# A change to a kernel

A Trainium2 kernel in raw Bass. Each change is traced through the code before it is run; then its result is given, and at the end why.

## The inputs

From the reference program:

~~~python
D_MODEL = 1024
BATCH = 1
SEQ = 256
DEPTH = 2
D_MIX = D_MODEL
DIFF_WIDTH = D_MIX // 2
DSA_WIDTH = D_MIX - DIFF_WIDTH
DIFF_HEADS = 4
DIFF_V_DIM = DIFF_WIDTH // DIFF_HEADS
DIFF_QK_DIM = DIFF_V_DIM // 2
DSA_HEADS = 4
DSA_HEAD_DIM = DSA_WIDTH // DSA_HEADS
IDX_HEADS = 8
IDX_DIM = 64
INDEX_TOPK = 256
ROPE_THETA = 500000.0
ROPE_FRACTION = 4
Q_BLOCK = 128
NORM_EPS = 1e-6
SUBLN_EPS = 1e-5
LN_EPS = 1e-6
SPLIT_SIZES = (
    DIFF_WIDTH, DIFF_WIDTH, DIFF_WIDTH, DIFF_WIDTH,
    DSA_WIDTH, DSA_WIDTH, DSA_WIDTH, DSA_WIDTH,
    IDX_HEADS * IDX_DIM, IDX_DIM, IDX_HEADS,
)
N_IN = sum(SPLIT_SIZES)
SPLIT_OFFSETS = [int(o) for o in np.cumsum(SPLIT_SIZES)[:-1]]
kernel_name = 'hybrid_diffattn_dsa_parallel_heads'
_drawn_inputs = setup_inputs
def setup_inputs(seed: int = 0) -> dict:
    key = jax.random.key(seed)
    ks = jax.random.split(key, 14)
    nrm = jax.random.normal
    f32 = jnp.float32
    return {
        'x': nrm(ks[0], (BATCH, SEQ, D_MODEL), f32),
        'positions': jnp.arange(SEQ, dtype=jnp.int32),
        'pre_norm_w': 1.0 + 0.02 * nrm(ks[1], (DEPTH, D_MODEL), f32),
        'post_norm_w': 1.0 + 0.02 * nrm(ks[2], (DEPTH, D_MODEL), f32),
        'w_in': nrm(ks[3], (DEPTH, D_MODEL, N_IN), f32) * D_MODEL ** -0.5,
        'w_out': nrm(ks[4], (DEPTH, D_MIX, D_MODEL), f32) * D_MIX ** -0.5,
        'lambda_q1': 0.1 * nrm(ks[5], (DEPTH, DIFF_QK_DIM), f32),
        'lambda_k1': 0.1 * nrm(ks[6], (DEPTH, DIFF_QK_DIM), f32),
        'lambda_q2': 0.1 * nrm(ks[7], (DEPTH, DIFF_QK_DIM), f32),
        'lambda_k2': 0.1 * nrm(ks[8], (DEPTH, DIFF_QK_DIM), f32),
        'diff_subln_w': 1.0 + 0.02 * nrm(ks[9], (DEPTH, DIFF_V_DIM), f32),
        'idx_k_norm_w': 1.0 + 0.02 * nrm(ks[10], (DEPTH, IDX_DIM), f32),
        'idx_k_norm_b': 0.02 * nrm(ks[11], (DEPTH, IDX_DIM), f32),
    }
def setup_inputs(seed=0):
    import zlib
    import numpy as np
    out = dict(_drawn_inputs(seed))
    spreads = {}
    factors = {}
    for name, (base, spread) in spreads.items():
        noise = np.random.default_rng([zlib.crc32(name.encode()), seed]).standard_normal(out[name].shape)
        drawn = base * np.exp(spread * noise) if base else spread * noise
        out[name] = __import__('jax').numpy.asarray(drawn.astype(out[name].dtype))
    for name, factor in factors.items():
        out[name] = (out[name] * factor).astype(out[name].dtype)
    return out
~~~

## The kernel

This version passes the check below. Parts that the changes do not touch are left out, as marked.

~~~python
from contextlib import ExitStack
import numpy as np
import concourse.bass as bass
from concourse import mybir
F32 = mybir.dt.float32
F32R = mybir.dt.float32r
I32 = mybir.dt.int32
ALU = mybir.AluOpType
ACT = mybir.ActivationFunctionType
AX = mybir.AxisListType
P = 128
DEPTH = 2
SEQ = 256
D_MODEL = 1024
WIDTH = 512
HEADS = 4
E = WIDTH // HEADS
DIFF_QK = E // 2
IDX_HEADS = 8
IDX_DIM = WIDTH // IDX_HEADS
N_IN = 9 * WIDTH + IDX_DIM + IDX_HEADS
TOPK = min(256, SEQ // 4)
ROPE_THETA = 500000.0
ROPE_FRACTION = 4
NORM_EPS, SUBLN_EPS, LN_EPS = 1e-6, 1e-5, 1e-6
BLOCKS = SEQ // P
KT = D_MODEL // P
FIRST_TILES = 2
SINGLE = 4
SPLIT = WIDTH // 2
CUTS = (slice(0, WIDTH), slice(WIDTH, D_MODEL))
LAST_CUTS = (slice(0, WIDTH), slice(WIDTH, WIDTH + SPLIT), slice(WIDTH + SPLIT, D_MODEL))
WARM_UP = 7
HALF = KT // 2
FREQ_AT = DEPTH * KT + DEPTH + BLOCKS
NEG = -1e30
TAKEN = -3e38
TAKEN_ABOVE = -2e38
IQ, MIXED, DG, SG, DQ, DK, SQ, SK, DV, SV = range(10)
PARTS = (8, 9, 3, 7, 0, 1, 4, 5, 2, 6)
TAIL_N = IDX_DIM + IDX_HEADS
CUT = (TAIL_N + WIDTH) // 2
WIDTHS = [CUT if c in (MIXED, DG) else WIDTH for c in range(10)]
CHUNKS = len(WIDTHS)
assert sum(WIDTHS) == N_IN
IN_UNITS = 2 * CHUNKS
UNITS = IN_UNITS + 4
GROUPS = BLOCKS * CHUNKS
RING = 4
assert UNITS % RING == 0
REST = [(c, b) for c in range(2, CHUNKS) for b in range(BLOCKS)]
def order(layer):
    return ([(0, 0), (0, 1), (1, 0), (1, 1)] if layer == 0 else [(0, 0), (1, 0), (0, 1), (1, 1)]) + REST
def place(layer, chunk, b):
    return order(layer).index((chunk, b))
HD = DIFF_QK // ROPE_FRACTION // 2
HS = E // ROPE_FRACTION // 2
NF = HD + HS
PRE_N = FREQ_AT + NF
XT_N = PRE_N + KT * SEQ
ROW = dict(lq1=DIFF_QK, lk1=DIFF_QK, lq2=DIFF_QK, lk2=DIFF_QK, ik_w=IDX_DIM, ik_b=IDX_DIM,
           post=D_MODEL, lam_init=1, one_minus=1)
AT = {}
for _name, _n in ROW.items():
    AT[_name] = (sum(ROW[x] for x in AT), sum(ROW[x] for x in AT) + _n)
ROW_N = sum(ROW.values())
T_IK, T_PD0, T_PD1A, T_SK, T_PD1B = 4, 5, 6, 7, 9
T_MD0, T_MS0, T_MS1 = 10, 11, 12
T_USES = 13
DKS, PS0, MD1S, PS1 = range(3, 7)
LANES = 32
SQUARES = P // LANES
S_IDX, S_DIFF0, S_DIFF1, S_DSA0, S_DSA1 = 0, 6, 8, 12, 13
S_USES = 15
SCORES_IN_O = (2, 3, 8, 9)
SCORES_IN_S = tuple(j for j in range(S_USES) if j not in SCORES_IN_O)
class Count:
    def __init__(self, sem, per_layer, before=0):
        self.sem, self.per_layer, self.before = sem, per_layer, before
    def at(self, layer, n):
        return layer * self.per_layer + (self.before + n)
def build_trunk(nc, x, x_t, rows, w_in, w_out, scratch, out):
    ctx = ExitStack()
    with ctx:
        def sb(name, shape, dt=F32):
            return ctx.enter_context(nc.sbuf_tensor(name, shape, dt))
        def pb(name, shape, dt=F32):
            return ctx.enter_context(nc.psum_tensor(name, shape, dt))
        def sem(name):
            return ctx.enter_context(nc.semaphore(name))
        def count(name, per_layer, before=0):
            return Count(sem(name), per_layer, before)
        raw = sb("w_raw", [P, RING, HALF, WIDTH])
        w_hi = sb("w_hi", [P, RING, HALF, WIDTH], F32R)
# ... lines 95 to 111 left out
        skT = iqT[:, :, :, :].rearrange("p b f t -> p (b f t)").rearrange("p (f s) -> p f s", f=HEADS)
        xt = sb("xt_pbuf", [P, XT_N])
        pbuf = xt[:, PRE_N:XT_N].rearrange("p (a n) -> p a n", n=WIDTH)
        pT = sb("pT", [P, 3, WIDTH])
        mixn = sb("mixn", [P, 2, WIDTH])
# ... lines 117 to 140 left out
        squares = mixn[:, :, :].rearrange("p b n -> p (b n)")
        mix_buf, mix_turned = (sqT[:, i, :, :].rearrange("p f t -> p (f t)") for i in range(2))
        prob_buf = {PS0: dkT[:, 0:2, :].rearrange("p f t -> p (f t)"), PS1: dqT[:, :, :, :].rearrange("p b f t -> p (b f t)")}
        A = [pb("bank_a0", [P, WIDTH]), pb("bank_a1", [P, WIDTH])]
        S = [pb("bank_s0", [P, WIDTH]), pb("bank_s1", [P, WIDTH])]
        T = [pb("bank_t0", [P, WIDTH]), pb("bank_t1", [P, WIDTH])]
        O = [pb("bank_o0", [P, WIDTH]), pb("bank_o1", [P, WIDTH])]
        def score_bank(j):
            return O[j % 2] if j in SCORES_IN_O else S[j % 2]
        Y = [A, S]
# ... lines 151 to 172 left out
        out_landed = sem("out_landed")
        t_filled = count("t_filled", T_USES, -T_IK)
        t_drained = count("t_drained", T_USES, -T_IK)
        s_filled = count("s_filled", S_USES)
        s_freed = count("s_freed", S_USES)
        exps_done = count("exps_done", S_USES - S_DIFF0)
        idx_used = count("idx_used", S_DIFF0)
        o_filled = count("o_filled", 4)
        o_squared = count("o_squared", 2)
        x_squared = count("x_squared", 2)
        y_squared = count("y_squared", 2 * BLOCKS)
        mean_ready = count("mean_ready", 2)
        rx_ready = count("rx_ready", 2)
        ry_ready = count("ry_ready", 2)
        ro_ready = count("ro_ready", 2)
        ik_var = count("ik_var", 1)
        ik_rstd = count("ik_rstd", 1)
        ik_ready = count("ik_ready", 1)
        h_hi_done = count("h_hi_done", 4, -4)
        h_lo_done = count("h_lo_done", 4, -4)
        rope_done = count("rope_done", 5)
        iq_filled, iq_copied = sem("iq_filled"), sem("iq_copied")
        iq_squares, iq_landed = sem("iq_squares"), sem("iq_landed")
        dk_squares, dk_put, dk_landed = count("dk_squares", 1), count("dk_put", 16 * SQUARES), count("dk_landed", 16 * BLOCKS)
        dq_squares, sq_squares = count("dq_squares", 1), count("sq_squares", 1)
        iq_put = sem("iq_put")
        dq_put, sq_put = count("dq_put", 16 * SQUARES), count("sq_put", 16 * SQUARES)
        dq_landed, sq_landed = count("dq_landed", 16), count("sq_landed", 16)
        rq_ready = count("rq_ready", BLOCKS)
        prob_squares = count("prob_squares", 2)
        prob_put = {n: count(f"prob_put{n}", 16 * SQUARES) for n in (PS0, PS1)}
        prob_landed = {n: count(f"prob_landed{n}", 16) for n in (PS0, PS1)}
        mix_squares, mix_put, mix_landed = count("mix_squares", 1), count("mix_put", 16 * SQUARES), count("mix_landed", 16)
        mix_split = count("mix_split", 1)
        subln_ready = count("subln_ready", 1)
        combined = count("combined", 3)
        mixn_ready = count("mixn_ready", 4, 2)
        lam_summed = count("lam_summed", 1)
        lam_exped = count("lam_exped", 1)
        y_split = sem("y_split")
# ... lines 213 to 222 left out
        def chunk_width(u):
            return WIDTHS[u // 2] if u < IN_UNITS else WIDTH
        def unit(ring, u):
            return ring[:, u % RING, :, 0:chunk_width(u)]
        def weights(layer, u):
            if u < IN_UNITS:
                width = WIDTHS[u // 2]
                k0, c0, w = u % 2 * HALF * P, sum(WIDTHS[:u // 2]), w_in
            else:
                width = WIDTH
                k0, c0, w = (u - IN_UNITS) // 2 * HALF * P, (u - IN_UNITS) % 2 * WIDTH, w_out
            return w[layer, k0:k0 + HALF * P, c0:c0 + width].rearrange("(k p) n -> p k n", p=P)
        def param(name):
            a, b = AT[name]
            return prm[:, a:b]
        def bank_of(layer, g):
            if layer == 0 and g in (2, 3):
                return S[g - 2]
            if layer == 0 and g in (4, 5):
                return O[g - 4]
            return A[g % 2]
# ... lines 244 to 246 left out
        def x_at(k):
            return PRE_N + k * SEQ
        def tile(ring, k):
            return ring[:, 0, k:k + 1, :]
        def corner(ring, c):
            return ring[:, 0, 0, c * SPLIT:(c + 1) * SPLIT]
        def piece(ring, u, i):
            return ring[:, u, FIRST_TILES * i:FIRST_TILES * (i + 1), :]
# ... lines 255 to 258 left out
        def _(sp):
            cuts = [0, x_at(1)] + [x_at(FIRST_TILES * q) for q in range(1, 4)] + [XT_N]
            def put(n, buf, written):
                for i in range(SQUARES):
                    to = scratch[n].rearrange("(j r) a (i c) -> i r a j c", j=SQUARES, i=SQUARES)[i]
                    sp.dma_start(to, buf[i * LANES:(i + 1) * LANES, :].rearrange("r (a j c) -> r a j c", j=SQUARES, c=LANES)).then_inc(written, 16)
            def put_probs(layer, n):
                sp.wait_ge(prob_squares.sem, prob_squares.at(layer, 1 if n == PS0 else 2))
                put(n, prob_buf[n], prob_put[n].sem)
            def get_probs(layer, n):
                sp.wait_ge(prob_put[n].sem, prob_put[n].at(layer, 16 * SQUARES))
                sp.wait_ge(o_filled.sem, o_filled.at(layer, 1 if n == PS0 else 2))
                dst = pT[:, 0, :] if n == PS0 else pT[:, 1:3, :].rearrange("p s n -> p (s n)")
                sp.dma_start(dst, scratch[n].rearrange("p a t -> p (a t)")).then_inc(prob_landed[n].sem, 16)
            def get(n, dst, landed):
                sp.dma_start(dst[:, :, :, :].rearrange("p b f t -> p (b f) t"), scratch[n]).then_inc(landed, 16)
            def turned(i):
                sp.dma_start(xt[:, cuts[i]:cuts[i + 1]], x_t[:, cuts[i]:cuts[i + 1]]).then_inc(xt_landed[i], 16)
            def first_tile(k, landed):
                sp.dma_start(tile(raw, k), weights(0, 0)[:, k:k + 1, :]).then_inc(landed, 16)
# ... lines 279 to 292 left out
            for layer in range(DEPTH):
                for u in range(UNITS - RING):
                    if layer and u == 8:
                        sp.wait_ge(iq_squares, 1)
                        put(0, squares, iq_put)
                        sp.wait_ge(iq_put, 16 * SQUARES)
                        get(0, iqT, iq_landed)
                    if u == 13:
                        sp.wait_ge(dq_squares.sem, dq_squares.at(layer, 1))
                        put(1, squares, dq_put.sem)
                    if u == 14:
                        sp.wait_ge(dq_put.sem, dq_put.at(layer, 16 * SQUARES))
                        get(1, dqT, dq_landed.sem)
                    if u == 14:
                        sp.wait_ge(dk_squares.sem, dk_squares.at(layer, 1))
                        put(DKS, squares, dk_put.sem)
                        sp.wait_ge(dk_put.sem, dk_put.at(layer, 16 * SQUARES))
                        for b in range(BLOCKS):
                            sp.dma_start(dkT[:, :, b * P:(b + 1) * P], scratch[DKS][:, b * HEADS:(b + 1) * HEADS, :]).then_inc(dk_landed.sem, 16)
                    if u == 16:
                        sp.wait_ge(sq_squares.sem, sq_squares.at(layer, 1))
                        put(2, squares, sq_put.sem)
                    if u == 17:
                        sp.wait_ge(sq_put.sem, sq_put.at(layer, 16 * SQUARES))
                        get(2, sqT, sq_landed.sem)
                    sp.wait_ge(lo_done.sem, lo_done.at(layer, u + 1))
                    sp.dma_start(unit(raw, u + RING), weights(layer, u + RING)).then_inc(raw_landed[u % RING].sem, 16)
                    if layer == 0 and u == 3:
                        sp.dma_start(prm[:, :], rows[0:1, :].to_broadcast([P, ROW_N])).then_inc(prm_landed.sem, 16)
                for u in range(RING):
                    if u == 0:
                        put_probs(layer, PS0)
                    if u == 1:
                        get_probs(layer, PS0)
                        put_probs(layer, PS1)
                        sp.wait_ge(mix_squares.sem, mix_squares.at(layer, 1))
                        put(MD1S, mix_buf, mix_put.sem)
                        get_probs(layer, PS1)
                    if u == 2:
                        sp.wait_ge(mix_put.sem, mix_put.at(layer, 16 * SQUARES))
                        sp.dma_start(mix_turned, scratch[MD1S].rearrange("p a t -> p (a t)")).then_inc(mix_landed.sem, 16)
                    if layer < DEPTH - 1:
                        sp.wait_ge(lo_done.sem, lo_done.at(layer, UNITS - RING + u + 1))
# ... lines 336 to 346 left out
        def _(pe):
            def turn_x(layer, b):
                for n in range(2):
                    pe.wait_ge(x_ready.sem, x_ready.at(layer, 2 * b + n + 1))
                    pe.wait_ge(t_drained.sem, t_drained.at(layer, 2 * b + n - 1))
                    for k in range(HALF):
                        at = (HALF * n + k) * P
                        mm = pe.transpose(T[n][:, k * P:(k + 1) * P], xres[:, b, at:at + P], ident[:, :])
                    mm.then_inc(t_filled.sem, 1)
            def body(layer):
                def bank_t(j):
                    if layer or j >= T_IK + 2:
                        pe.wait_ge(t_drained.sem, t_drained.at(layer, j - 1))
                    return T[j % 2]
                def bank_s(j):
                    if j < 2:
                        pe.wait_ge(y_read.sem, y_read.at(layer, 0))
                    elif j == 2:
                        pe.wait_ge(mixn_ready.sem, mixn_ready.at(layer, 0))
                    elif j in SCORES_IN_S:
                        before = max(i for i in SCORES_IN_S if i < j and i % 2 == j % 2)
                        pe.wait_ge(s_freed.sem, s_freed.at(layer, before + 1))
                    return score_bank(j)
                def turn(j, parts):
                    bank = bank_t(j)
                    for n, part in enumerate(parts):
                        mm = pe.transpose(bank[:, n * P:(n + 1) * P], part, ident[:, :])
                    mm.then_inc(t_filled.sem, 1)
                def turn_nat(j, slot, rope):
                    pe.wait_ge(rope_done.sem, rope_done.at(layer, rope))
                    for n in range(2):
                        turn(j + n, [nat[:, slot, b, f * P:(f + 1) * P] for f in (2 * n, 2 * n + 1) for b in range(BLOCKS)])
# ... lines 379 to 398 left out
                    def step(x, w, b, ks, stop=False, part=slice(0, WIDTH)):
                        for k in ks:
                            mm = pe.matmul(A[b][:, part], x[:, k, b * P:(b + 1) * P], w[:, k // HALF, k % HALF, part],
                                           start=x is h_hi and w is w_hi and k == 0 and part.start == 0, stop=stop and k == KT - 1)
                        return mm
# ... lines 404 to 453 left out
                def first(g):
                    if layer == 0 and g < 6:
                        pass
                    elif layer == 0 and g < 8:
                        pe.wait_ge(proj_moved.sem, proj_moved.at(layer, g - 5))
                    elif g < 2:
                        pe.wait_ge(y_read.sem, y_read.at(layer, -1))
                    else:
                        pe.wait_ge(proj_moved.sem, proj_moved.at(layer, g - 1))
                    mm = part_of(g, 0)
                    if order(layer)[g][1] == 1:
                        mm.then_inc(first_half_used.sem, 1)
                def second(g):
                    part_of(g, 1).then_inc(proj_done.sem, 1)
                def index_logits(j, b, pairs):
                    banks, n = (bank_s(j), bank_s(j + 1)), P * (b + 1)
                    for i, pair in enumerate(pairs):
                        for odd in range(2):
                            rows_h = slice(IDX_DIM * odd, IDX_DIM * (odd + 1))
                            mm = pe.matmul(banks[odd][:, i * n:(i + 1) * n], iqT[rows_h, b, pair, :],
                                           ikT[rows_h, 0:n], start=True, stop=True)
                            if i == len(pairs) - 1:
                                mm.then_inc(s_filled.sem, 1)
                def diff_scores(j, b, heads):
                    banks, n = (bank_s(j), bank_s(j + 1)), P * (b + 1)
                    for i, h in enumerate(heads):
                        for m in range(2):
                            rows_m = slice(DIFF_QK * m, DIFF_QK * (m + 1))
                            mm = pe.matmul(banks[m][:, i * n:(i + 1) * n], dqT[rows_m, b, h, :],
                                           dkT[rows_m, h, 0:n], start=True, stop=True)
                            if i == len(heads) - 1:
                                mm.then_inc(s_filled.sem, 1)
                def dsa_scores(j, b, heads):
                    bank, n = bank_s(j), P * (b + 1)
                    for i, h in enumerate(heads):
                        mm = pe.matmul(bank[:, i * n:(i + 1) * n], sqT[:, b, h, :],
                                       skT[:, h, 0:n], start=True, stop=True)
                    mm.then_inc(s_filled.sem, 1)
                def turn_probs(j, use, b, heads):
                    n = P * (b + 1)
                    turn(j, [pbuf[:, use % 4, i * n + t * P:i * n + (t + 1) * P] for i in range(heads) for t in range(b + 1)])
                def values(o, b, v, tiles, moved):
                    pe.wait_ge(proj_moved.sem, proj_moved.at(layer, moved))
                    pe.wait_ge(mixn_ready.sem, mixn_ready.at(layer, o - 1))
                    for h, parts in enumerate(tiles):
                        for t, part in enumerate(parts):
                            mm = pe.matmul(O[o % 2][:, h * E:(h + 1) * E], part, v[:, t, h * E:(h + 1) * E],
                                           start=(t == 0), stop=(t == len(parts) - 1))
                    mm.then_inc(o_filled.sem, 1)
                def slot(i, n):
                    return pT[:, i, n * P:(n + 1) * P]
                def turn_mix(j, i, o):
                    pe.wait_ge(mixn_ready.sem, mixn_ready.at(layer, o + 1))
                    turn(j, [mixn[:, i, k * P:(k + 1) * P] for k in range(HALF)])
# ... lines 508 to 546 left out
                first(8)
                pe.wait_ge(t_drained.sem, t_drained.at(layer, T_IK + 1))
                if layer:
                    pe.wait_ge(iq_landed, 16)
# ... lines 551 to 566 left out
                first(14)
                second(14)
                pe.wait_ge(dq_landed.sem, dq_landed.at(layer, dq_landed.per_layer))
                pe.wait_ge(dk_landed.sem, dk_landed.at(layer, dk_landed.per_layer))
                diff_scores(6, 0, range(HEADS))
                diff_scores(8, 1, (0, 1))
                first(15)
                second(15)
                diff_scores(10, 1, (2, 3))
                first(16)
                pe.wait_ge(combined.sem, combined.at(layer, 1))
                turn_probs(T_PD0, 6, 0, HEADS)
                pe.wait_ge(combined.sem, combined.at(layer, 2))
                turn_probs(T_PD1A, 8, 1, 2)
                second(16)
                turn_nat(T_SK, 0, 5)
                first(17)
                pe.wait_ge(t_drained.sem, t_drained.at(layer, T_SK + 2))
                pe.wait_ge(sq_landed.sem, sq_landed.at(layer, sq_landed.per_layer))
                dsa_scores(12, 0, range(HEADS))
                pe.wait_ge(combined.sem, combined.at(layer, 3))
                turn_probs(T_PD1B, 10, 1, 2)
                pe.wait_ge(t_drained.sem, t_drained.at(layer, T_PD0 + 1))
                values(0, 0, v_diff, [[slot(0, h)] for h in range(HEADS)], place(layer, DV, 0) + 1)
                second(17)
                first(18)
                dsa_scores(13, 1, (0, 1))
                dsa_scores(14, 1, (2, 3))
                pe.wait_ge(t_drained.sem, t_drained.at(layer, T_PD1B + 1))
                values(1, 1, v_diff, [[slot(1 + h // 2, 2 * (h % 2) + t) for t in range(2)] for h in range(HEADS)],
                       place(layer, DV, 1) + 1)
                second(18)
                turn_mix(T_MD0, 0, 0)
                first(19)
                second(19)
                pe.wait_ge(prob_landed[PS0].sem, prob_landed[PS0].at(layer, 16))
                values(2, 0, v_dsa, [[slot(0, h)] for h in range(HEADS)], place(layer, SV, 0) + 1)
                pe.wait_ge(t_drained.sem, t_drained.at(layer, T_MD0 + 1))
                out_part(0, 0, 0)
                turn_mix(T_MS0, 0, 2)
                pe.wait_ge(proj_moved.sem, proj_moved.at(layer, GROUPS))
                out_part(0, 0, 1)
                pe.wait_ge(t_drained.sem, t_drained.at(layer, T_MS0 + 1))
                out_part(1, 0, 0)
                pe.wait_ge(prob_landed[PS1].sem, prob_landed[PS1].at(layer, 16))
                values(3, 1, v_dsa, [[slot(1 + h // 2, 2 * (h % 2) + t) for t in range(2)] for h in range(HEADS)],
                       place(layer, SV, 1) + 1)
                out_part(1, 0, 1).then_inc(y_done.sem, 1)
# ... lines 615 to 617 left out
                out_part(0, 1, 1).then_inc(out_unit_used.sem, 1)
                pe.wait_ge(t_drained.sem, t_drained.at(layer, T_MS1 + 1))
                out_part(1, 1, 0).then_inc(out_unit_used.sem, 1)
                if layer < DEPTH - 1:
# ... lines 622 to 630 left out
        def _(act):
            def split_hi(layer, u):
                if u >= RING:
                    v = u - RING
                    if v % 2 == 0:
                        act.wait_ge(first_half_used.sem, first_half_used.at(layer, v // 2 + 1))
                    else:
                        act.wait_ge(proj_done.sem, proj_done.at(layer, place(layer, v // 2, 1) + 1))
                act.wait_ge(raw_landed[u % RING].sem, raw_landed[u % RING].at(layer, 16 * (u // RING + 1)))
                act.activation(unit(w_hi, u), unit(raw, u), ACT.Copy).then_inc(hi_done.sem, 1)
            def x_hi(layer, b):
                for n in range(2):
                    j = 2 * b + n
                    act.wait_ge(t_drained.sem, t_drained.at(layer, j + 1))
                    act.activation(h_hi[:, HALF * n:HALF * (n + 1), b * P:(b + 1) * P],
                                   pT[:, j % 3, :].rearrange("p (k t) -> p k t", k=HALF), ACT.Copy).then_inc(h_hi_done.sem, 1)
            def square_x(layer, b):
                if layer:
                    act.wait_ge(x_ready.sem, x_ready.at(layer, 2 * b + 2))
                else:
                    act.wait_ge(x_landed[b], 16)
                act.activation(nat[:, b, :, :].rearrange("p a n -> p (a n)"), xres[:, b, :], ACT.Square,
                               accum_out=ms_x[:, b:b + 1]).then_inc(x_squared.sem, 1)
            def turned(k):
                act.activation(h_hi[:, k, :], xt[:, x_at(k):x_at(k + 1)], ACT.Copy, scale=pre[:, 0, k:k + 1]).then_inc(turned_hi, 1)
            def high(part, landed, done):
                act.wait_ge(landed, 16)
                act.activation(part(w_hi), part(raw), ACT.Copy).then_inc(done, 1)
            def body(layer):
                def move(g):
                    chunk, b = order(layer)[g]
                    bank = bank_of(layer, g)
                    act.wait_ge(proj_done.sem, proj_done.at(layer, g + 1))
                    if chunk == MIXED:
                        act.activation(ikn[:, b, :], bank[:, 0:TAIL_N], ACT.Copy, scale=rx[:, b:b + 1])
                        act.activation(gate[:, b, 0, 0:CUT - TAIL_N], bank[:, TAIL_N:CUT], ACT.Silu,
                                       scale=rx[:, b:b + 1]).then_inc(proj_moved.sem, 1)
                        return
                    dst = {DG: gate[:, b, 0, CUT - TAIL_N:WIDTH], SG: gate[:, b, 1, :], DV: v_diff[:, b, :],
                           SV: v_dsa[:, b, :], IQ: nat[:, 0, b, :], DQ: nat[:, 1, b, :], DK: nat[:, 0, b, :],
                           SQ: nat[:, 1, b, :], SK: nat[:, 0, b, :]}[chunk]
                    if g == place(layer, 0, b):
                        act.wait_ge(rx_ready.sem, rx_ready.at(layer, b + 1))
                    if chunk in (DQ, SQ):
                        act.wait_ge(rq_ready.sem, rq_ready.at(layer, b + 1))
                    if layer and chunk == DK:
                        act.wait_ge(iq_squares, 1)
                    if chunk == SQ:
                        act.wait_ge(dq_squares.sem, dq_squares.at(layer, 1))
                    if chunk == SK:
                        act.wait_ge(dk_squares.sem, dk_squares.at(layer, 1))
                    root = {DQ: rd, SQ: rs}.get(chunk, rx)
                    act.activation(dst, bank[:, 0:WIDTHS[chunk]], ACT.Silu if chunk in (DG, SG) else ACT.Copy,
                                   scale=root[:, b:b + 1]).then_inc(proj_moved.sem, 1)
                def relu(j):
                    act.wait_ge(s_filled.sem, s_filled.at(layer, j + 1))
                    if j >= 4:
                        act.wait_ge(idx_used.sem, idx_used.at(layer, j - 3))
                    act.activation(pbuf[:, j % 4, :], score_bank(j)[:, :], ACT.Relu).then_inc(s_freed.sem, 1)
                def exps(j, b, n_rows):
                    n, r = P * (b + 1), 4 * (j % 4)
                    act.wait_ge(s_freed.sem, s_freed.at(layer, j + 1))
                    for i in range(n_rows):
                        terms = pbuf[:, j % 4, i * n:(i + 1) * n]
                        ins = act.activation(terms, terms, ACT.Exp, scale=-1.0,
                                             bias=neg_max[:, r + i:r + i + 1], accum_out=sums[:, r + i:r + i + 1])
                    ins.then_inc(exps_done.sem, 1)
                def square_o(b):
                    act.wait_ge(o_filled.sem, o_filled.at(layer, b + 1))
                    for h in range(HEADS):
                        ins = act.activation(mixn[:, b, h * E:(h + 1) * E], O[b][:, h * E:(h + 1) * E], ACT.Square,
                                             accum_out=ms_o[:, HEADS * b + h:HEADS * b + h + 1])
                    ins.then_inc(o_squared.sem, 1)
                def square_y(b, n):
                    def square(bank, width, total, at=0):
                        act.activation(nat[:, b, n, at:at + width], bank[:, 0:width], ACT.Square, scale=D_MODEL ** -0.5,
                                       accum_out=total).then_inc(y_squared.sem, 1)
                    total = ep[:, 2 * b + n:2 * b + n + 1]
                    if layer == DEPTH - 1 and (b, n) == (1, 1):
                        act.wait_ge(y_split, 1)
                        square(ends[0], SPLIT, total)
                        act.wait_ge(y_done.sem, y_done.at(layer, 2))
                        square(ends[1], SPLIT, last_ms, SPLIT)
                        return
                    if (b, n) == (1, 0):
# ... lines 716 to 719 left out
                act.wait_ge(y_done.sem, y_done.at(layer, 0))
                split_hi(layer, 3)
                if layer == 0:
                    square_x(layer, 0)
# ... lines 724 to 752 left out
                move(9)
                split_hi(layer, 13)
                move(10)
                split_hi(layer, 14)
                move(11)
                act.wait_ge(lam_summed.sem, lam_summed.at(layer, 1))
                act.activation(lam_e, lam_s, ACT.Exp).then_inc(lam_exped.sem, 1)
                split_hi(layer, 15)
                move(12)
                split_hi(layer, 16)
                move(13)
                move(14)
                exps(6, 0, 4)
                exps(7, 0, 4)
                split_hi(layer, 17)
                exps(8, 1, 2)
                exps(9, 1, 2)
                move(15)
                split_hi(layer, 18)
                exps(10, 1, 2)
                exps(11, 1, 2)
                split_hi(layer, 19)
                move(16)
                split_hi(layer, 20)
                exps(12, 0, 4)
                move(17)
                square_o(0)
                split_hi(layer, 21)
                exps(13, 1, 2)
                exps(14, 1, 2)
                square_o(1)
                move(18)
                split_hi(layer, 22)
                move(19)
                split_hi(layer, 23)
                square_y(0, 0)
                square_y(0, 1)
                if layer < DEPTH - 1:
                    act.wait_ge(out_unit_used.sem, out_unit_used.at(layer, 1))
                    split_hi(layer + 1, 0)
                    act.wait_ge(out_unit_used.sem, out_unit_used.at(layer, 2))
                    split_hi(layer + 1, 1)
                    act.wait_ge(out_unit_used.sem, out_unit_used.at(layer, 3))
                    split_hi(layer + 1, 2)
                square_y(1, 0)
                if layer < DEPTH - 1:
# ... lines 799 to 832 left out
        def _(dve):
            steps = [0]
            def split_lo(layer, u):
                dve.wait_ge(hi_done.sem, hi_done.at(layer, u + 1))
                dve.tensor_tensor(unit(w_lo, u), unit(raw, u), unit(w_hi, u).bitcast(F32), ALU.subtract).then_inc(lo_done.sem, 1)
            def drain_x(layer, b):
                for n in range(2):
# ... lines 840 to 844 left out
                    dve.tensor_tensor(pT[:, j % 3, :].rearrange("p (k t) -> p k t", k=HALF),
                                      T[j % 2][:, :].rearrange("p (k t) -> p k t", k=HALF), w, ALU.mult).then_inc(t_drained.sem, 1)
                for n in range(2):
                    j = 2 * b + n
# ... lines 849 to 852 left out
            def body(layer):
                steps[0] = 0
                def mark(ins):
                    steps[0] += 1
                    ins.then_inc(dve_chain.sem, 1)
                def settle():
                    dve.wait_ge(dve_chain.sem, dve_chain.at(layer, steps[0]))
                def link(ins):
                    mark(ins)
                    settle()
                def drain(j, dst, scale=None):
                    dve.wait_ge(t_filled.sem, t_filled.at(layer, j + 1))
                    if scale is None:
                        ins = dve.tensor_copy(dst, T[j % 2][:, 0:dst.free_size()])
                    else:
                        ins = dve.tensor_scalar(dst, T[j % 2][:, :], scale, None, ALU.mult)
                    ins.then_inc(t_drained.sem, 1)
                def drain_pair(j, dst, scale=None):
                    for n in range(2):
                        drain(j + n, dst[:, 2 * n:2 * n + 2, :].rearrange("p f t -> p (f t)"), scale)
                def turn_squares(slot, rope, done):
                    dve.wait_ge(rope_done.sem, rope_done.at(layer, rope))
                    dve.transpose(squares, nat[:, slot, :, :].rearrange("p b n -> p (b n)")).then_inc(done, 1)
                def turn_probs(n, use):
                    dve.wait_ge(exps_done.sem, exps_done.at(layer, use + 1 - S_DIFF0))
                    probs = pbuf[:, 0, :] if n == PS0 else pbuf[:, 1:3, :].rearrange("p s n -> p (s n)")
                    dve.transpose(prob_buf[n], probs).then_inc(prob_squares.sem, 1)
                def drain_mix(j, dst_hi, dst_lo, b, weight=None):
                    dve.wait_ge(t_filled.sem, t_filled.at(layer, j + 1))
                    part = (slice(None), slice(0, HALF), slice(b * P, (b + 1) * P))
                    src = T[j % 2][:, :].rearrange("p (k t) -> p k t", k=HALF)
                    if weight is None:
                        link(dve.tensor_copy(dst_hi[part], src))
                        ins = dve.tensor_tensor(dst_lo[part], src, dst_hi[part].bitcast(F32), ALU.subtract)
                    else:
                        link(dve.tensor_scalar(dst_hi[part], src, weight, None, ALU.mult))
                        ins = dve.scalar_tensor_tensor(out=dst_lo[part], in0=src, scalar=weight, in1=dst_hi[part].bitcast(F32),
                                                       op0=ALU.mult, op1=ALU.subtract)
                    ins.then_inc(t_drained.sem, 1)
                def turn_mix():
                    dve.wait_ge(mixn_ready.sem, mixn_ready.at(layer, 2))
                    dve.transpose(mix_buf, mixn[:, 1, :]).then_inc(mix_squares.sem, 1)
                def split_mix():
                    dve.wait_ge(mix_landed.sem, mix_landed.at(layer, 16))
                    part = (slice(None), slice(0, HALF), slice(P, 2 * P))
                    src = mix_turned.rearrange("p (k t) -> p k t", k=HALF)
                    link(dve.tensor_scalar(m_hi[part], src, subln, None, ALU.mult))
                    dve.scalar_tensor_tensor(out=m_lo[part], in0=src, scalar=subln, in1=m_hi[part].bitcast(F32),
                                             op0=ALU.mult, op1=ALU.subtract).then_inc(mix_split.sem, 1)
# ... lines 902 to 932 left out
                def index_sum(j, b, heads):
                    dve.wait_ge(s_freed.sem, s_freed.at(layer, j + 1))
                    n = P * (b + 1)
                    for i, h in enumerate(heads):
                        first = causal[:, P:SEQ] if b == 0 else causal[:, :]
                        ins = dve.scalar_tensor_tensor(out=work[b][:, :], in0=pbuf[:, j % 4, i * n:(i + 1) * n],
                                                       scalar=iw[:, IDX_HEADS * b + h:IDX_HEADS * b + h + 1],
                                                       in1=first if h == 0 else work[b][:, :], op0=ALU.mult, op1=ALU.add)
                        if i < len(heads) - 1:
                            link(ins)
                    ins.then_inc(idx_used.sem, 1)
                    dve.wait_ge(idx_used.sem, idx_used.at(layer, j + 1))
                def choose(b, rounds):
                    for _ in range(rounds):
                        link(dve.max(top8[:, :], work[b][:, :]))
                        link(dve.match_replace(work[b][:, :], top8[:, :], work[b][:, :], TAKEN))
                def mask_unchosen(b):
                    link(dve.tensor_scalar(work[b][:, :], work[b][:, :], TAKEN_ABOVE, NEG, ALU.is_gt, ALU.mult))
                    if b == 0:
                        link(dve.tensor_tensor(work[b][:, :], work[b][:, :], causal[:, P:SEQ], ALU.min))
                def mask_scores(j, b, n_rows, mask):
                    dve.wait_ge(s_filled.sem, s_filled.at(layer, j + 1))
                    if j in (10, 11):
                        dve.wait_ge(t_filled.sem, t_filled.at(layer, T_PD0 + 1))
                    n, r = P * (b + 1), 4 * (j % 4)
                    for i in range(n_rows):
                        ins = dve.tensor_tensor_reduce(pbuf[:, j % 4, i * n:(i + 1) * n], score_bank(j)[:, i * n:(i + 1) * n], mask,
                                                       -1.0, -TAKEN, ALU.add, ALU.min, neg_max[:, r + i:r + i + 1])
                    ins.then_inc(s_freed.sem, 1)
                def combine(j, b, n_heads, kept_at):
                    n, r = P * (b + 1), 4 * (j % 4)
                    dve.wait_ge(exps_done.sem, exps_done.at(layer, j + 2 - S_DIFF0))
                    first, second = sums[:, r:r + n_heads], sums[:, r + 4:r + 4 + n_heads]
                    ratio, kept = inv[:, r + 4:r + 4 + n_heads], sum_sq[:, HEADS * b + kept_at:HEADS * b + kept_at + n_heads]
                    mark(dve.scalar_tensor_tensor(out=kept, in0=first, scalar=E * SUBLN_EPS, in1=first, op0=ALU.mult, op1=ALU.mult))
                    link(dve.reciprocal(ratio, second))
                    link(dve.scalar_tensor_tensor(out=ratio, in0=ratio, scalar=neg_lam, in1=first, op0=ALU.mult, op1=ALU.mult))
                    for i in range(n_heads):
                        p0 = pbuf[:, j % 4, i * n:(i + 1) * n]
                        p1 = pbuf[:, j % 4 + 1, i * n:(i + 1) * n]
                        ins = dve.scalar_tensor_tensor(out=p0, in0=p1, scalar=inv[:, r + 4 + i:r + 5 + i], in1=p0, op0=ALU.mult, op1=ALU.add)
                        if i < n_heads - 1:
                            mark(ins)
                    ins.then_inc(combined.sem, 1)
                def gated(o, scalars):
                    b, mixer = o % 2, o // 2
                    for h in range(HEADS):
                        part = slice(h * E, (h + 1) * E)
                        ins = dve.scalar_tensor_tensor(out=mixn[:, b, part], in0=O[b][:, part], scalar=scalars[h],
                                                       in1=gate[:, b, mixer, part], op0=ALU.mult, op1=ALU.mult)
                    ins.then_inc(mixn_ready.sem, 1)
                def gate_diff(b):
                    dve.wait_ge(ro_ready.sem, ro_ready.at(layer, b + 1))
                    gated(b, [ro[:, HEADS * b + h:HEADS * b + h + 1] for h in range(HEADS)])
                def gate_dsa(b):
                    for use in ((12,), (13, 14))[b]:
                        r, n = 4 * (use % 4), 4 if b == 0 else 2
                        mark(dve.reciprocal(inv[:, r:r + n], sums[:, r:r + n]))
                    settle()
                    dve.wait_ge(o_filled.sem, o_filled.at(layer, 3 + b))
                    gated(2 + b, [inv[:, (h if b == 0 else 4 * (1 + h // 2) + h % 2):][:, 0:1] for h in range(HEADS)])
                def weight_y(b):
                    def weigh(bank, part):
                        return dve.tensor_tensor(y_w[:, b, part], bank[:, 0:part.stop - part.start], param("post")[:, part], ALU.mult)
# ... lines 997 to 1007 left out
                def residual(b):
                    dve.wait_ge(y_read.sem, y_read.at(layer, b + 1))
                    dve.wait_ge(ry_ready.sem, ry_ready.at(layer, b + 1))
                    for part in (LAST_CUTS if layer == DEPTH - 1 and b == 1 else CUTS):
                        dve.scalar_tensor_tensor(out=xres[:, b, part], in0=y_w[:, b, part], scalar=ry[:, b:b + 1],
                                                 in1=xres[:, b, part], op0=ALU.mult, op1=ALU.add).then_inc(x_ready.sem, 1)
# ... lines 1014 to 1049 left out
                if layer:
                    dve.wait_ge(iq_put, 16 * SQUARES)
                turn_squares(1, 2, dq_squares.sem)
                choose(0, 4)
                split_lo(layer, 13)
                choose(0, 4)
                mask_unchosen(0)
                dve.wait_ge(dq_put.sem, dq_put.at(layer, 16 * SQUARES))
                turn_squares(0, 3, dk_squares.sem)
                split_lo(layer, 14)
                choose(1, 3)
                split_lo(layer, 15)
                choose(1, 2)
                split_lo(layer, 16)
                mask_scores(6, 0, 4, causal[:, P:SEQ])
                mask_scores(7, 0, 4, causal[:, P:SEQ])
                mask_scores(8, 1, 2, causal[:, :])
                mask_scores(9, 1, 2, causal[:, :])
                dve.wait_ge(lam_exped.sem, lam_exped.at(layer, 1))
                link(dve.tensor_tensor(neg_lam, lam_e[:, 1:2], lam_e[:, 0:1], ALU.subtract))
                link(dve.tensor_tensor(neg_lam, neg_lam, param("lam_init"), ALU.subtract))
                combine(6, 0, HEADS, 0)
                dve.wait_ge(dk_put.sem, dk_put.at(layer, 16 * SQUARES))
                turn_squares(1, 4, sq_squares.sem)
                combine(8, 1, 2, 0)
                split_lo(layer, 17)
                choose(1, 2)
                drain(T_PD0, pT[:, 0, :])
                mask_scores(10, 1, 2, causal[:, :])
                mask_scores(11, 1, 2, causal[:, :])
                drain(T_PD1A, pT[:, 1, :])
                choose(1, 1)
                drain_pair(T_SK, skT)
                combine(10, 1, 2, 2)
                split_lo(layer, 18)
                mask_scores(12, 0, 4, work[0][:, :])
                drain(T_PD1B, pT[:, 2, :])
                mask_unchosen(1)
                turn_probs(PS0, 12)
                split_lo(layer, 19)
                mask_scores(13, 1, 2, work[1][:, :])
                mask_scores(14, 1, 2, work[1][:, :])
                gate_diff(0)
                split_lo(layer, 20)
                turn_probs(PS1, 14)
                dve.wait_ge(subln_ready.sem, subln_ready.at(layer, 1))
                gate_diff(1)
                turn_mix()
                drain_mix(T_MD0, m_hi, m_lo, 0, subln)
                split_lo(layer, 21)
                gate_dsa(0)
                split_lo(layer, 22)
                drain_mix(T_MS0, h_hi, h_lo, 0)
                split_lo(layer, 23)
                split_mix()
                gate_dsa(1)
                weight_y(0)
                residual(0)
                drain_mix(T_MS1, h_hi, h_lo, 1)
                if layer < DEPTH - 1:
                    split_lo(layer + 1, 0)
                    split_lo(layer + 1, 1)
                    drain_x(layer + 1, 0)
                weight_y(1)
                if layer < DEPTH - 1:
                    split_lo(layer + 1, 2)
                residual(1)
                assert steps[0] == DVE_STEPS, steps[0]
# ... lines 1118 to 1122 left out
            def low_turned(k):
                dve.wait_ge(turned_hi, k + 1)
                dve.scalar_tensor_tensor(out=h_lo[:, k, :], in0=xt[:, x_at(k):x_at(k + 1)], scalar=pre[:, 0, k:k + 1],
                                         in1=h_hi[:, k, :].bitcast(F32), op0=ALU.mult, op1=ALU.subtract).then_inc(turned_lo, 1)
            def low(part, hi, n, done):
                dve.wait_ge(hi, n)
                dve.tensor_tensor(part(w_lo), part(raw), part(w_hi).bitcast(F32), ALU.subtract).then_inc(done, 1)
# ... lines 1130 to 1152 left out
            def root_x(layer, b):
                pool.wait_ge(x_squared.sem, x_squared.at(layer, b + 1))
                mean = ep[:, 4 + b:5 + b]
                pool.tensor_scalar(mean, ms_x[:, b:b + 1], 1.0 / D_MODEL, NORM_EPS, ALU.mult, ALU.add).then_inc(mean_ready.sem, 1)
                pool.wait_ge(mean_ready.sem, mean_ready.at(layer, b + 1))
                pool.tensor_tensor(rx[:, b:b + 1], mean, neg_half[:, 0:1], ALU.pow).then_inc(rx_ready.sem, 1)
                pool.wait_ge(rx_ready.sem, rx_ready.at(layer, b + 1))
                pool.tensor_scalar(rd[:, b:b + 1], rx[:, b:b + 1], DIFF_QK ** -0.5, None, ALU.mult)
                pool.tensor_scalar(rs[:, b:b + 1], rx[:, b:b + 1], E ** -0.5, None, ALU.mult).then_inc(rq_ready.sem, 1)
            def settle_setup(ins):
                setup[0] += 1
                ins.then_inc(pool_setup, 1)
                pool.wait_ge(pool_setup, setup[0])
            def rotary_tables():
                pool.wait_ge(trig_ready, 1)
                for t, heads, half, at in ((0, IDX_HEADS, HD, 0), (2, HEADS, HS, HD)):
                    sin, cos = (trig[:, 4 + i, :].rearrange("p (b f) -> p b f", b=BLOCKS)[:, :, None, at:at + half]
                                .to_broadcast([P, BLOCKS, heads, half]) for i in range(2))
                    c, s = (tab[:, t + i, :].rearrange("p (b h d) -> p b h d", b=BLOCKS, h=heads) for i in range(2))
                    for part in range(2):
                        to = slice(part * half, (part + 1) * half)
                        settle_setup(pool.tensor_copy(c[:, :, :, to], cos))
                        settle_setup(pool.tensor_scalar(s[:, :, :, to], sin, (-1.0, 1.0)[part], None, ALU.mult))
# ... lines 1176 to 1195 left out
                def link(ins):
                    steps[0] += 1
                    ins.then_inc(pool_chain.sem, 1)
                    pool.wait_ge(pool_chain.sem, pool_chain.at(layer, steps[0]))
                def inverse_root(dst, src, floor, tmp, signal):
                    link(pool.tensor_tensor(tmp, src, floor, ALU.add))
                    pool.tensor_tensor(dst, tmp, neg_half[:, 0:dst.free_size()], ALU.pow).then_inc(signal.sem, 1)
# ... lines 1203 to 1261 left out
DVE_STEPS = 81
POOL_STEPS = 22
def kernel(x, positions, pre_norm_w, post_norm_w, w_in, w_out, lambda_q1, lambda_k1, lambda_q2, lambda_k2,
# ... lines 1265 to 1284 left out
    args = [nc.dram_tensor(f"in_{name}", a.shape, mybir.dt.from_np(a.dtype), kind="ExternalInput").ap() for name, a in arrays.items()]
    result = nc.dram_tensor("out", (1, SEQ, D_MODEL), F32, kind="ExternalOutput").ap()
    scratch = [nc.dram_tensor(f"turned{i}", (P, HEADS if i in (PS0, MD1S) else BLOCKS * HEADS, P), F32).ap() for i in range(PS1 + 1)]
# ... lines 1288 to 1291 left out
~~~

## The check

Each version is built for the chip and then run in the instruction-level simulator with its race detector on. The run must end, and the outputs must be finite and agree with the reference within bounds. A version can fail by a data race, a semaphore race, a deadlock, NaN or inf, wrong values, a read of memory that it has not written, or a refusal by the build. The simulator fills memory that was never written with NaN and refuses most reads of bytes that still belong to an earlier tile.

## Change 1, to the kernel above

~~~diff
--- before.py
+++ after.py
@@ -64,10 +64,10 @@
 for _name, _n in ROW.items():
     AT[_name] = (sum(ROW[x] for x in AT), sum(ROW[x] for x in AT) + _n)
 ROW_N = sum(ROW.values())
-T_IK, T_PD0, T_PD1A, T_SK, T_PD1B = 4, 5, 6, 7, 9
-T_MD0, T_MS0, T_MS1 = 10, 11, 12
-T_USES = 13
-DKS, PS0, MD1S, PS1 = range(3, 7)
+T_IK, T_PD0, T_PD1A, T_PD1B = 4, 5, 6, 7
+T_MD0, T_MS0, T_MS1 = 8, 9, 10
+T_USES = 11
+DKS, SKS, PS0, MD1S, PS1 = range(3, 8)
 LANES = 32
 SQUARES = P // LANES
 S_IDX, S_DIFF0, S_DIFF1, S_DSA0, S_DSA1 = 0, 6, 8, 12, 13
@@ -194,6 +194,7 @@
         iq_filled, iq_copied = sem("iq_filled"), sem("iq_copied")
         iq_squares, iq_landed = sem("iq_squares"), sem("iq_landed")
         dk_squares, dk_put, dk_landed = count("dk_squares", 1), count("dk_put", 16 * SQUARES), count("dk_landed", 16 * BLOCKS)
+        sk_squares, sk_put, sk_landed = count("sk_squares", 1), count("sk_put", 16 * SQUARES), count("sk_landed", 16 * BLOCKS)
         dq_squares, sq_squares = count("dq_squares", 1), count("sq_squares", 1)
         iq_put = sem("iq_put")
         dq_put, sq_put = count("dq_put", 16 * SQUARES), count("sq_put", 16 * SQUARES)
@@ -309,6 +310,12 @@
                         sp.wait_ge(dk_put.sem, dk_put.at(layer, 16 * SQUARES))
                         for b in range(BLOCKS):
                             sp.dma_start(dkT[:, :, b * P:(b + 1) * P], scratch[DKS][:, b * HEADS:(b + 1) * HEADS, :]).then_inc(dk_landed.sem, 16)
+                    if u == 18:
+                        sp.wait_ge(sk_squares.sem, sk_squares.at(layer, 1))
+                        put(SKS, squares, sk_put.sem)
+                        sp.wait_ge(sk_put.sem, sk_put.at(layer, 16 * SQUARES))
+                        for b in range(BLOCKS):
+                            sp.dma_start(skT[:, :, b * P:(b + 1) * P], scratch[SKS][:, b * HEADS:(b + 1) * HEADS, :]).then_inc(sk_landed.sem, 16)
                     if u == 16:
                         sp.wait_ge(sq_squares.sem, sq_squares.at(layer, 1))
                         put(2, squares, sq_put.sem)
@@ -579,17 +586,16 @@
                 pe.wait_ge(combined.sem, combined.at(layer, 2))
                 turn_probs(T_PD1A, 8, 1, 2)
                 second(16)
-                turn_nat(T_SK, 0, 5)
                 first(17)
-                pe.wait_ge(t_drained.sem, t_drained.at(layer, T_SK + 2))
-                pe.wait_ge(sq_landed.sem, sq_landed.at(layer, sq_landed.per_layer))
-                dsa_scores(12, 0, range(HEADS))
                 pe.wait_ge(combined.sem, combined.at(layer, 3))
                 turn_probs(T_PD1B, 10, 1, 2)
                 pe.wait_ge(t_drained.sem, t_drained.at(layer, T_PD0 + 1))
                 values(0, 0, v_diff, [[slot(0, h)] for h in range(HEADS)], place(layer, DV, 0) + 1)
                 second(17)
                 first(18)
+                pe.wait_ge(sq_landed.sem, sq_landed.at(layer, sq_landed.per_layer))
+                pe.wait_ge(sk_landed.sem, sk_landed.at(layer, sk_landed.per_layer))
+                dsa_scores(12, 0, range(HEADS))
                 dsa_scores(13, 1, (0, 1))
                 dsa_scores(14, 1, (2, 3))
                 pe.wait_ge(t_drained.sem, t_drained.at(layer, T_PD1B + 1))
@@ -774,12 +780,12 @@
                 split_hi(layer, 19)
                 move(16)
                 split_hi(layer, 20)
-                exps(12, 0, 4)
                 move(17)
                 square_o(0)
-                split_hi(layer, 21)
+                exps(12, 0, 4)
                 exps(13, 1, 2)
                 exps(14, 1, 2)
+                split_hi(layer, 21)
                 square_o(1)
                 move(18)
                 split_hi(layer, 22)
@@ -1077,19 +1083,20 @@
                 drain(T_PD0, pT[:, 0, :])
                 mask_scores(10, 1, 2, causal[:, :])
                 mask_scores(11, 1, 2, causal[:, :])
+                dve.wait_ge(sq_put.sem, sq_put.at(layer, 16 * SQUARES))
+                turn_squares(0, 5, sk_squares.sem)
                 drain(T_PD1A, pT[:, 1, :])
                 choose(1, 1)
-                drain_pair(T_SK, skT)
                 combine(10, 1, 2, 2)
                 split_lo(layer, 18)
+                mask_unchosen(1)
+                drain(T_PD1B, pT[:, 2, :])
+                split_lo(layer, 19)
                 mask_scores(12, 0, 4, work[0][:, :])
-                drain(T_PD1B, pT[:, 2, :])
-                mask_unchosen(1)
-                turn_probs(PS0, 12)
-                split_lo(layer, 19)
                 mask_scores(13, 1, 2, work[1][:, :])
                 mask_scores(14, 1, 2, work[1][:, :])
                 gate_diff(0)
+                turn_probs(PS0, 12)
                 split_lo(layer, 20)
                 turn_probs(PS1, 14)
                 dve.wait_ge(subln_ready.sem, subln_ready.at(layer, 1))
~~~

### Trace

1. The diff, hunk by hunk.
 - Constants: `T_SK` goes; `T_PD1B` 9→7, `T_MD0, T_MS0, T_MS1` 10,11,12→8,9,10, `T_USES` 13→11. `SKS` = 4 is new; `PS0, MD1S, PS1` become 5, 6, 7.
 - New counts `sk_squares`, `sk_put` (64 a layer), `sk_landed` (32 a layer).
 - SP: a block at `u == 18` puts `squares` into `scratch[SKS]` and loads `skT`.
 - PE: `turn_nat(T_SK, 0, 5)` and its drain wait go; `dsa_scores(12, ...)` with its `sq_landed` wait moves from before `values(0, ...)` to after `first(18)`, with a new `sk_landed` wait.
 - ACT: `exps(12, 0, 4)` moves behind `square_o(0)`; `split_hi(layer, 21)` moves behind `exps(14, 1, 2)`.
 - DVE: a wait on `sq_put` and `turn_squares(0, 5, sk_squares.sem)` are added; `drain_pair(T_SK, skT)` goes; `mask_unchosen(1)`, the T_PD1B drain, `split_lo(layer, 19)`, `mask_scores(12)` and `turn_probs(PS0, 12)` are reordered.

2. Do the renumbered T uses still match banks and counts? Parities hold: PD1B 9→7 stays on T[1], MD0 on T[0], MS0 on T[1], MS1 on T[0]. With `before` -4, layer 0 runs from j=4 (count 1 when drained) to j=10 (count 7). Layer 1 `at(1, 0)` = 11-4 = 7, so the layers join. `bank_t(7)` waits for `at(layer, 6)`, which means j=5 has drained, the last user of T[1]. `bank_t(8)` waits for j=6 on T[0]. The DVE drains run 5, 6, 7, 8, the order of the PE fills. This is consistent.

3. Is the scratch shape right? The list has `PS1 + 1` = 8 entries; SKS=4 is not in `(PS0, MD1S)`, so it gets (128, 8, 128), the shape DKS has. `put` writes 4 DMAs of 16 each, 64, which is `16 * SQUARES`. The two loads move `scratch[SKS][:, b*4:(b+1)*4, :]` to `skT[:, :, b*128:(b+1)*128]`, 32 in all, which is what PE waits for. SP waits for `sk_put` in full before the loads.

4. `skT` is a view of `iqT`. Could the loads overwrite iqT while PE still reads it? The loads follow `sk_squares`, which DVE signals after `mask_scores(6, ...)`. That waits `s_filled` 7, an increment of `diff_scores(6, ...)`, issued on PE after the index logits. The Trainium skill says matmuls complete in program order, so those reads are over.

5. Does the new chain deadlock? DVE `turn_squares(0, 5, ...)` needs `sq_put` 64, which SP issues at u=16 after `sq_squares`; the load wait there is `lo_done` 17, from `split_lo(layer, 16)`, earlier on DVE. It also needs `rope_done` 5, which rests on `move(15)`; ACT reaches that after `exps(9, ...)`, whose `mask_scores(9, ...)` is earlier on DVE. The rope body is left out. SP at u=17 needs `lo_done` 18, that is `split_lo(layer, 17)`, also earlier. PE's `sk_landed` wait then gets its 32. DVE reaches `mask_scores(12)` after `split_lo(layer, 19)`; `split_hi(layer, 19)` needs raw unit 19, loaded at u=15. ACT `square_o(0)` needs `values(0, ...)`, which PE issues before the new wait. No cycle shows.

6. Do the pbuf slots stay safe? Use 12 writes slot 0, last read by PE's T_PD1A transposes of use 8; `drain(T_PD1A, ...)` waits for that fill first. Use 14 writes slot 2, read by T_PD1B; `drain(T_PD1B, ...)` still precedes it. Score banks: 12 and 14 share S[0], and `bank_s(14)` waits `s_freed` 13, from `mask_scores(12)`. `exps` stay in order 12, 13, 14, so `exps_done` 7 and 9 for PS0 and PS1 hold.

7. Who else touches `squares`? It is `mixn[:, :, :]` flattened, both halves. `turn_squares(0, 5, ...)` overwrites it after the full `sq_put`, so the SQ read is closed. The next reader is SP's `put(SKS, squares, sk_put.sem)`: four DMAs, each reading 32 partitions of the whole 1024 columns.

8. The next writer of those bytes is ACT: `act.activation(mixn[:, b, h * E:(h + 1) * E], O[b]..., ACT.Square, ...)` in `square_o(0)`, writing columns 0 to 511. Is it held until `sk_put` has reached 64? Its own wait is `o_filled.at(layer, 1)`, incremented by the last matmul of `values(0, 0, ...)`.
 - What stands before `values(0, ...)` on PE: `first(17)`; `combined` 3; `turn_probs(T_PD1B, ...)`; the T_PD0 drain; `proj_moved` 17; `mixn_ready.at(layer, -1)`, a count of an earlier stage.
 - `combined` 3 comes from `combine(10, ...)`, behind `turn_squares(0, 5, ...)` on DVE. That places the write of `squares` earlier, but not SP's reads of it.
 - Before the change, `sq_landed` and `dsa_scores(12, ...)` stood ahead of `values(0, ...)`, and `exps(12, 0, 4)` ahead of `square_o(0)` on ACT. Both are now behind.

9. Could another ACT wait close it? `split_hi(layer, 18)`, `19` and `20` wait for raw units that SP loads at u=14, 15 and 16, ahead of the u=18 block. `move(16)` and `move(17)` wait for `proj_done` 17 and 18, from `second(16)` and `second(17)`, which use weight unit 17, split long before. The `part_of` lines are left out, but the printed data they need for chunk 8 involve no SKS transfer. The first raw unit that does imply `sk_put` is 22, and `split_hi(layer, 22)` follows `square_o(1)`. So no printed line orders `square_o(0)` after the SKS put.

10. Is the overlap merely formal? SP must pass u=17 and its sqT load issue, then issue four DMAs. The Trainium skill puts about 2 µs of fixed cost on a DMA and gives only the completion semaphore as proof that it is done. In that time PE needs only `combine(10, ...)`, one set of transposes, short value matmuls and `second(17)`. Either order is allowed, so the access pair is unordered in both layers. If ACT ran first, squared attention values would also reach `skT`.

11. What about the later writers of mixn? `square_o(1)` follows `exps(12)` to `exps(14)`, which rest on `s_freed` 13, hence `s_filled` 13, hence `sk_landed`; closed. `gate_diff(0)` follows `mask_scores(12)`, closed by the same chain. Only the first square is exposed.

12. Weighing: counts, banks, shapes and progress hold. The fault is ACT's write of `mixn[:, 0, :]` in `square_o(0)` against the SP DMA read of `squares` for SKS, with no semaphore between them. Wrong values could follow, but the unordered pair exists on every schedule and a race detector should meet it first. The forecast is a data race.

Verdict before the run: it fails with a data race (chance of passing: 5 in 100).

### Result

The version failed with a data race.

~~~text
RaceCondition: Single-core race (core 0)
WRITE(mixn) without proper synchronization with prior op READ(mixn) that updates sk_put to 16, but this WRITE only waited on sk_put >= 0. The prior op is SDMA packets on HWDGE queue of SP (qSPDynamicHW) engines 0,1,2,3,4,5,6,7,8,9,10,11,12,13,14,15 (#49 on engine 0).
Prior Instruction I-126 :  SP DMACopy wait:S[sk_squares]>=1 out=[dt.float32@turned4_set:[[128, 256], [32768, 4], [1, 32]]] in=[dt.float32@mixn_set:[[1024, 32], [32, 32], [1, 32]]] queue=qSPDynamicHW mode=Copy oob_is_err=True cce_op=AluOpType.bypass single_packet=False ant_dge_precooked=False  update:S[sk_put]+=16
Current Instruction I-2275 : ACT Activation wait:S[o_filled]>=1 out=[dt.float32@mixn_set:[[1024, 128], [1, 128]], dt.float32@st_set+16:[[160, 128], [1, 1]]] in=[dt.float32@bank_o0_set:[[512, 128], [1, 128]], 0, 1, 0] func=ActivationFunctionType.Square 
~~~

## Trying a fix

Step 8 found this: I-2275 is `square_o(0)` after `o_filled` 1, and I-126 is a read by `put(SKS, ...)` bringing `sk_put` to 16. ACT needs all four reads finished, so it must wait for 64 per layer directly before `square_o(0)`; step 11 closes the later writers.

~~~diff
--- before.py
+++ after.py
@@ -782,4 +782,5 @@
                 split_hi(layer, 20)
                 move(17)
+                act.wait_ge(sk_put.sem, sk_put.at(layer, 16 * SQUARES))
                 square_o(0)
                 exps(12, 0, 4)
~~~

The wait covers all four SKS reads in each layer. SP reaches that put through `lo_done` 18 and `sk_squares`; these need `split_hi(layer, 17)` and `move(15)`, both earlier on ACT, so no cycle shows. The next layer's increments follow SP's own wait for 64, so the count is safe. The remaining risk is a second fault that the first hid, perhaps around the loads of `skT` or the left-out rope lines. A pass is likely. Chance of passing: 88 in 100.

The patched version passed the check.

The pass confirms that the full wait on `sk_put` closes the reported race in the simulator and brings no deadlock there; the patched version was not run on a chip. The patch cures the fault. It gives up letting the first square overlap the reads of `squares`, and otherwise keeps the change. The same wait on PE before `values(0, ...)` would also order the write, but would hold the matmuls too.

## Why change 1 failed

The rule comes from the Trainium skill: engines synchronise only through semaphores, and only a DMA's full increment shows that it has finished. In the kernel before the change, PE waited for `sq_landed` ahead of `values(0, ...)`, so the last put out of `squares`, then the SQ one, had finished before the square.

A chip would be exposed too: ACT could overwrite bytes still being read, and wrong keys could reach `skT` (not run).

The trace in hindsight. The forecast was right. Step 8 decided it, by asking whether `square_o(0)` is held until `sk_put` reaches 64, and step 9 ruled out the ACT waits of `split_hi(layer, 18)`, `19` and `20` and of `move(16)` and `move(17)`.

Step 10 is false in "PE needs only `combine(10, ...)`, one set of transposes": `values(0, ...)` also waits for `proj_moved` 17, from `move(16)`, which ACT issues after `exps(11, 1, 2)` and `split_hi(layer, 19)`, and ACT itself passes `split_hi(layer, 20)` before the square. The pair stays unordered all the same.

Steps 5 and 9 touch the left-out rope and `part_of` lines. The result settles the race in layer 0; step 10's layer 1 claim is not named by the message. The patched version's pass settles step 5's deadlock doubt in the simulator.

To carry over. When a DMA out of a shared buffer is added, or a wait that ordered such a DMA is moved later, check each next writer of that buffer for a path to the DMA's full completion count, including writers that used to be ordered through the moved wait.
